# Order of the paired semaphore waits in the SP and Vector wait helpers and in the attention head's rope-partner matmul

A Trainium2 kernel in raw Bass, reviewed for correctness before it was run.

## The reference

~~~python
import math
import jax, jax.numpy as jnp
from jax import lax
import numpy as np
D_MODEL = 1024
BATCH = 1
SEQ = 512
DEPTH = 1
HG_HEADS = 4
HG_KDIM = 128
HG_VDIM = 128
HG_WIDTH = HG_HEADS * HG_VDIM
HG_FDIM = HG_HEADS * HG_KDIM
HG_CHUNK = 64
ATT_HEADS = 4
ATT_HEAD_DIM = 128
ATT_WIDTH = ATT_HEADS * ATT_HEAD_DIM
IDX_HEADS = 8
IDX_DIM = 64
INDEX_TOPK_MAX = 256
QUERY_BLOCK = 128
D_MIX = HG_WIDTH + ATT_WIDTH
ROPE_THETA = 500000.0
ROPE_FRACTION = 4
D_FF = -(-8 * D_MODEL // (3 * 256)) * 256
N_MOD = 6
EPS = 1e-6
IN_SIZES = (HG_FDIM, HG_FDIM, HG_WIDTH, HG_WIDTH,
            ATT_WIDTH, ATT_WIDTH, ATT_WIDTH,
            IDX_HEADS * IDX_DIM, IDX_DIM, IDX_HEADS)
D_IN = sum(IN_SIZES)
kernel_name = "hymba_hgrn2_dsa_block"
def rmsnorm(x, gain):
    xf = x.astype(jnp.float32)
    y = xf * lax.rsqrt(jnp.mean(xf * xf, axis=-1, keepdims=True) + EPS)
    return (y * gain.astype(jnp.float32)).astype(x.dtype)
def layernorm(x, w, b):
    xf = x.astype(jnp.float32)
    mu = jnp.mean(xf, axis=-1, keepdims=True)
    var = jnp.mean(jnp.square(xf - mu), axis=-1, keepdims=True)
    y = (xf - mu) * lax.rsqrt(var + EPS)
    return (y * w.astype(jnp.float32) + b.astype(jnp.float32)).astype(x.dtype)
def partial_rope(x, positions):
    d = x.shape[-1]
    rot = d // ROPE_FRACTION
    half = rot // 2
    inv_freq = ROPE_THETA ** (-jnp.arange(half, dtype=jnp.float32) / half)
    ang = positions.astype(jnp.float32)[..., None] * inv_freq
    cos = jnp.cos(ang)[:, :, None, :]
    sin = jnp.sin(ang)[:, :, None, :]
    xf = x.astype(jnp.float32)
    x1, x2, xp = xf[..., :half], xf[..., half:rot], xf[..., rot:]
    out = jnp.concatenate([x1 * cos - x2 * sin, x2 * cos + x1 * sin, xp], axis=-1)
    return out.astype(x.dtype)
def hgrn2_mixer(q, f_raw, i, g_out, lower_bound, out_norm):
    B, T, _ = q.shape
    nc = T // HG_CHUNK
    dt = q.dtype
    qf = jax.nn.silu(q.astype(jnp.float32)) * HG_KDIM ** -0.5
    f = lower_bound + (1.0 - lower_bound) * jax.nn.sigmoid(f_raw.astype(jnp.float32))
    k = 1.0 - f
    logf = jnp.log(f)
    def chunks(a, d):
        return a.reshape(B, nc, HG_CHUNK, HG_HEADS, d).transpose(1, 0, 3, 2, 4)
    qc, kc = chunks(qf, HG_KDIM), chunks(k, HG_KDIM)
    gc = jnp.cumsum(chunks(logf, HG_KDIM), axis=3)
    vc = chunks(i.astype(jnp.float32), HG_VDIM)
    causal = jnp.tril(jnp.ones((HG_CHUNK, HG_CHUNK), dtype=bool))
    def step(S, inp):
        qb, kb, vb, gb = inp
        o_inter = jnp.einsum('bhtk,bhkv->bhtv', qb * jnp.exp(gb), S)
        diff = gb[:, :, :, None, :] - gb[:, :, None, :, :]
        decay = jnp.exp(jnp.where(causal[None, None, :, :, None], diff, -jnp.inf))
        A = jnp.einsum('bhtk,bhsk,bhtsk->bhts', qb, kb, decay)
        o_intra = jnp.einsum('bhts,bhsv->bhtv', A, vb)
        g_last = gb[:, :, -1]
        S_new = jnp.exp(g_last)[..., None] * S + jnp.einsum(
            'bhsk,bhsv->bhkv', kb * jnp.exp(g_last[:, :, None, :] - gb), vb)
        return S_new, o_inter + o_intra
    S0 = jnp.zeros((B, HG_HEADS, HG_KDIM, HG_VDIM), jnp.float32)
    _, o = lax.scan(step, S0, (qc, kc, vc, gc))
    o = o.transpose(1, 0, 3, 2, 4).reshape(B, T, HG_HEADS, HG_VDIM)
    o = o * lax.rsqrt(jnp.mean(o * o, axis=-1, keepdims=True) + EPS)
    o = o * out_norm.astype(jnp.float32).reshape(HG_HEADS, HG_VDIM)
    o = o.reshape(B, T, HG_WIDTH) * jax.nn.silu(g_out.astype(jnp.float32))
    return o.astype(dt)
def dsa_mixer(q, k, v, q_idx, k_idx, w_idx, positions, k_norm_w, k_norm_b):
    B, T, _ = q.shape
    topk = min(INDEX_TOPK_MAX, T // 4)
    nb = T // QUERY_BLOCK
    q = partial_rope(q.reshape(B, T, ATT_HEADS, ATT_HEAD_DIM), positions)
    k = partial_rope(k.reshape(B, T, ATT_HEADS, ATT_HEAD_DIM), positions)
    v = v.reshape(B, T, ATT_HEADS, ATT_HEAD_DIM)
    q_idx = partial_rope(q_idx.reshape(B, T, IDX_HEADS, IDX_DIM), positions)
    k_idx = layernorm(k_idx, k_norm_w, k_norm_b)
    k_idx = partial_rope(k_idx[:, :, None, :], positions)[:, :, 0, :]
    w_idx = w_idx * (IDX_HEADS ** -0.5 * IDX_DIM ** -0.5)
    key_pos = jnp.arange(T, dtype=jnp.int32)
    gather = jax.vmap(lambda a, ix: a[ix])
    scale = ATT_HEAD_DIM ** -0.5
    def to_blocks(a):
        return a.reshape(B, nb, QUERY_BLOCK, *a.shape[2:]).swapaxes(0, 1)
    def block(args):
        qi, wi, qb, tq = args
        s = jnp.einsum('bqhd,bsd->bqhs', qi, k_idx)
        score = jnp.einsum('bqh,bqhs->bqs', wi, jax.nn.relu(s)).astype(jnp.float32)
        score = jnp.where(key_pos[None, None, :] <= tq[None, :, None], score, -jnp.inf)
        _, idx = lax.top_k(score, topk)
        valid = idx <= tq[None, :, None]
        ks = gather(k, idx)
        vs = gather(v, idx)
        logits = jnp.einsum('bqhd,bqkhd->bhqk', qb, ks).astype(jnp.float32) * scale
        logits = jnp.where(valid[:, None], logits, -jnp.inf)
        p = jax.nn.softmax(logits, axis=-1).astype(vs.dtype)
        return jnp.einsum('bhqk,bqkhd->bqhd', p, vs)
    o = lax.map(block, (to_blocks(q_idx), to_blocks(w_idx), to_blocks(q),
                        key_pos.reshape(nb, QUERY_BLOCK)))
    return o.swapaxes(0, 1).reshape(B, T, ATT_WIDTH)
def setup_inputs(seed: int = 0) -> dict:
    key = jax.random.key(seed)
    ks = jax.random.split(key, 20)
    nrm = lambda k, shape, s: jax.random.normal(k, shape, jnp.float32) * s
    gain = lambda k, shape: 1.0 + 0.02 * jax.random.normal(k, shape, jnp.float32)
    x = nrm(ks[0], (BATCH, SEQ, D_MODEL), 1.0)
    c = nrm(ks[1], (BATCH, D_MODEL), 1.0)
    positions = (jnp.arange(SEQ, dtype=jnp.int32)[None, :]
                 + jax.random.randint(ks[2], (BATCH, 1), 0, 4096, dtype=jnp.int32))
    return {
        "x": x,
        "c": c,
        "positions": positions,
        "w_ada": nrm(ks[3], (DEPTH, D_MODEL, N_MOD * D_MODEL), 0.5 * D_MODEL ** -0.5),
        "b_ada": nrm(ks[4], (DEPTH, N_MOD * D_MODEL), 0.01),
        "norm_pre_mix": gain(ks[5], (DEPTH, D_MODEL)),
        "norm_post_mix": gain(ks[6], (DEPTH, D_MODEL)),
        "norm_pre_ffn": gain(ks[7], (DEPTH, D_MODEL)),
        "norm_post_ffn": gain(ks[8], (DEPTH, D_MODEL)),
        "w_in": nrm(ks[9], (DEPTH, D_MODEL, D_IN), D_MODEL ** -0.5),
        "hgrn_lower_bound": nrm(ks[10], (DEPTH + 1, HG_FDIM), 1.0),
        "hgrn_out_norm": gain(ks[11], (DEPTH, HG_WIDTH)),
        "idx_k_norm_w": gain(ks[12], (DEPTH, IDX_DIM)),
        "idx_k_norm_b": nrm(ks[13], (DEPTH, IDX_DIM), 0.02),
        "w_out": nrm(ks[14], (DEPTH, D_MIX, D_MODEL), D_MIX ** -0.5),
        "w_ffn_in": nrm(ks[15], (DEPTH, D_MODEL, 2 * D_FF), D_MODEL ** -0.5),
        "w_ffn_out": nrm(ks[16], (DEPTH, D_FF, D_MODEL), D_FF ** -0.5),
    }
def reference(x, c, positions, w_ada, b_ada, norm_pre_mix, norm_post_mix, norm_pre_ffn,
              norm_post_ffn, w_in, hgrn_lower_bound, hgrn_out_norm, idx_k_norm_w, idx_k_norm_b,
              w_out, w_ffn_in, w_ffn_out):
    split_points = np.cumsum(IN_SIZES)[:-1].tolist()
    lb_all = jnp.cumsum(jax.nn.softmax(hgrn_lower_bound.astype(jnp.float32), axis=0), axis=0)
    for layer in range(DEPTH):
        mod = jax.nn.silu(c) @ w_ada[layer] + b_ada[layer]
        sh_m, sc_m, gt_m, sh_f, sc_f, gt_f = [m[:, None, :] for m in jnp.split(mod, N_MOD, axis=-1)]
        h = rmsnorm(x, norm_pre_mix[layer]) * (1.0 + sc_m) + sh_m
        proj = h @ w_in[layer]
        (hq, hf, hi, hg, aq, ak, av, iq, ik, iw) = jnp.split(proj, split_points, axis=-1)
        o_hg = hgrn2_mixer(hq, hf, hi, hg, lb_all[layer], hgrn_out_norm[layer])
        o_att = dsa_mixer(aq, ak, av, iq, ik, iw, positions,
                          idx_k_norm_w[layer], idx_k_norm_b[layer])
        y = jnp.concatenate([o_hg, o_att], axis=-1) @ w_out[layer]
        x = x + gt_m * rmsnorm(y, norm_post_mix[layer])
        h = rmsnorm(x, norm_pre_ffn[layer]) * (1.0 + sc_f) + sh_f
        gate, up = jnp.split(h @ w_ffn_in[layer], 2, axis=-1)
        y = (jax.nn.silu(gate) * up) @ w_ffn_out[layer]
        x = x + gt_f * rmsnorm(y, norm_post_ffn[layer])
    return x
_drawn_inputs = setup_inputs
def setup_inputs(seed=0):
    import zlib
    import numpy as np
    out = dict(_drawn_inputs(seed))
    spreads = {}
    factors = {'b_ada': 3.092,
     'norm_pre_mix': 4.832,
     'norm_post_mix': 8.0,
     'norm_pre_ffn': 22.583,
     'norm_post_ffn': 35.699,
     'hgrn_out_norm': 8.0,
     'idx_k_norm_w': 8.0,
     'idx_k_norm_b': 8.0}
    for name, (base, spread) in spreads.items():
        noise = np.random.default_rng([zlib.crc32(name.encode()), seed]).standard_normal(out[name].shape)
        drawn = base * np.exp(spread * noise) if base else spread * noise
        out[name] = __import__('jax').numpy.asarray(drawn.astype(out[name].dtype))
    for name, factor in factors.items():
        out[name] = (out[name] * factor).astype(out[name].dtype)
    return out
~~~

## The kernel before

This version passed the check below.

Parts that the change does not touch are left out, as marked.

~~~python
from contextlib import ExitStack
import numpy as np
import concourse.bass as bass
from concourse import mybir
P = 128
D_MODEL = 1024
SEQ = 512
HG_HEADS = 4
ATT_HEADS = 4
HEAD = 128
IDX_HEADS = 8
IDX_DIM = 64
TOPK = min(256, SEQ // 4)
D_FF = -(-8 * D_MODEL // (3 * 256)) * 256
ROPE_THETA = 500000.0
EPS = 1e-6
KT = D_MODEL // P
TT = SEQ // P
FT = D_FF // P
COL_Q, COL_F, COL_I, COL_G = 0, 512, 1024, 1536
COL_AQ, COL_AK, COL_AV, COL_IQ, COL_IK = 2048, 2560, 3072, 3584, 4096
IK_COLS = IDX_DIM + IDX_HEADS
D_IN = COL_IK + IK_COLS
G_IDX, G_HG, G_ATT, G_OUT, G_FIN, G_FOUT = 0, 5, 21, 33, 41, 85
N_GROUPS = G_FOUT + FT
U_HG, U_ATT, U_OUT, U_FIN, U_FOUT = (1, 1, 1, 2), (5, 5, 5), (9, 9), (13, 13, 9, 6), (24, 24)
LEVELS = 10
ROUNDS = TOPK // 8
NEG = -1e30
TAKEN = -3e38
C_BADA, C_C, C_PRE_MIX, C_POST_MIX, C_PRE_FFN, C_POST_FFN, C_ONORM, C_LB = 0, 48, 56, 64, 72, 80, 88, 92
N_PRM = 100
def build(nc, x, c, positions, w_ada, b_ada, norm_pre_mix, norm_post_mix, norm_pre_ffn, norm_post_ffn, w_in,
          hgrn_lower_bound, hgrn_out_norm, idx_k_norm_w, idx_k_norm_b, w_out, w_ffn_in, w_ffn_out, rope_const, out):
    f32, f32r, u32, i32 = mybir.dt.float32, mybir.dt.float32r, mybir.dt.uint32, mybir.dt.int32
    ALU, ACT = mybir.AluOpType, mybir.ActivationFunctionType
    ds = bass.ds
    ctx = ExitStack()
    with ctx:
        def sb(name, cols, dt=f32, parts=P):
            return ctx.enter_context(nc.sbuf_tensor(name, [parts, cols], dt))
        def sem(name):
            return ctx.enter_context(nc.semaphore(name))
# ... lines 44 to 67 left out
        gate_cols = sb("gate_cols", 2 * KT)
        hg_par = sb("hg_par", 3 * HG_HEADS)
        hp = sb("hp", 3)
        lb_diff = sb("lb_diff", HG_HEADS)
        eps = sb("eps", 1)
        w_tok = sb("w_tok", IDX_HEADS * TT)
        ss, rstd = sb("ss", 16), sb("rstd", 8)
        top8 = sb("top8", 24)
        mx, nmx, rs, ri = sb("mx", TT), sb("nmx", TT), sb("rs", TT), sb("ri", TT)
        def part(t, at, n=SEQ):
            return t[:, at:at + n]
        f_, q_sig, q_raw, g_sig, g_raw, q_f, k_b, tot, i_t, i_tok, o_sq, o_rstd, o_n = (
            part(act, n * SEQ) for n in range(13))
        att_hg = act[:, 13 * SEQ:13 * SEQ + 2560]
        at_diag = att_hg.rearrange("p (c x) -> p c x", x=SEQ + P)[:, :, 0:P]
        xn = part(act, 0, TT * D_MODEL)
        h32 = [part(act, 4096), part(act, 4608)]
        junk = part(act, 5120, 1024)
        y_tmp = [part(act, 6144), part(act, 6656)]
        diag = part(act, 0, 2048)
        ang = [part(act, 7168 + SEQ * n) for n in range(4)]
        pos_i = part(act, 9216)
        xr = part(res, 0, TT * D_MODEL)
        iq = part(res, 0, 2048)
        ik, ikw, r_tmp = part(res, 2048), part(res, 2560), part(res, 3072)
        relu = [part(res, 3584), part(res, 4096)]
        r_tmp2 = part(res, 4608)
        pt = part(res, 0, 2048)
        aq, ak, av, av_tok = part(res, 2048), part(res, 2560), part(res, 3072), part(res, 3584)
        p_off = [4096, 4224, 4480, 4864]
        probs = [part(res, p_off[t], P * (t + 1)) for t in range(TT)]
        gate_mix, gate_ffn = part(score, 0, 1024), part(res, 4096, 1024)
        s_off = [None, 0, 256, 640]
        b_off = [0, 128, 384, 768]
        sc_t = [None] + [part(score, s_off[t], P * (t + 1)) for t in range(1, TT)]
        bias_t = [part(bias, b_off[t], P * (t + 1)) for t in range(TT)]
        cos_h, sin_h, cos_i, sin_i = (part(rope, n * SEQ) for n in range(4))
        silu_g = [part(adaw[0], 0), part(adaw[0], SEQ)]
        ps = [ctx.enter_context(nc.psum_tensor(f"ps{b}", [P, SEQ], f32)) for b in range(8)]
        const_step, consts = sem("const_step"), sem("consts")
        prm_loaded, x_loaded, pos_loaded = sem("prm_loaded"), sem("x_loaded"), sem("pos_loaded")
        x_again = sem("x_again")
        prm_mm, prm_ok, silu_ok, lbd_ok, lb_ok = sem("prm_mm"), sem("prm_ok"), sem("silu_ok"), sem("lbd_ok"), sem("lb_ok")
        small = sem("small")
        ada_loaded = [sem(f"ada_loaded{s}") for s in range(2)]
        ada_used, mod_ok, scale_ok = sem("ada_used"), sem("mod_ok"), sem("scale_ok")
        w_loaded = [sem(f"w_loaded{s}") for s in range(4)]
        hi_ok, lo_ok, group_done = sem("hi_ok"), sem("lo_ok"), sem("group_done")
        acc_free = [sem(f"acc_free{b}") for b in range(2)]
        ang_step, sin_ok = sem("ang_step"), sem("sin_ok")
        ss_ok, ln_ok, rstd_ok, xn_ok = sem("ss_ok"), sem("ln_ok"), sem("rstd_ok"), sem("xn_ok")
        xt_mm, h32_ok, hhi_ok, hlo_ok = sem("xt_mm"), sem("h32_ok"), sem("hhi_ok"), sem("hlo_ok")
        idx_raw, idx_swap, idx_t, idx_ok = sem("idx_raw"), sem("idx_swap"), sem("idx_t"), sem("idx_ok")
        ikm_mm, ikc_ok, iksq_ok, ikv_mm, ikln, ikr_ok = (sem(n) for n in (
            "ikm_mm", "ikc_ok", "iksq_ok", "ikv_mm", "ikln", "ikr_ok"))
        ikn_step, ikn_ok, ikd_mm, ik_ok, wt_mm, wt_ok = (sem(n) for n in (
            "ikn_step", "ikn_ok", "ikd_mm", "ik_ok", "wt_mm", "wt_ok"))
        sc_mm, sc_relu, sc_acc, causal_ok = sem("sc_mm"), sem("sc_relu"), sem("sc_acc"), sem("causal_ok")
        top_max, top_rep, bias_ok = sem("top_max"), sem("top_rep"), sem("bias_ok")
        f_sig, f_ok, hp_ok, q_ok, i_raw, iv_mm, iv_ok, g_ok, gs_ok = (sem(n) for n in (
            "f_sig", "f_ok", "hp_ok", "q_ok", "i_raw", "iv_mm", "iv_ok", "g_ok", "gs_ok"))
        lvl_ready, lvl_mm, lvl_out, tot_ok = sem("lvl_ready"), sem("lvl_mm"), sem("lvl_out"), sem("tot_ok")
        o_mm, osq_ok, oss_mm, oln_ok, ors_ok, on_ok, hg_out = (sem(n) for n in (
            "o_mm", "osq_ok", "oss_mm", "oln_ok", "ors_ok", "on_ok", "hg_out"))
        a_raw, a_swap, a_t, a_rope, v_mm, v_ok = (sem(n) for n in ("a_raw", "a_swap", "a_t", "a_rope", "v_mm", "v_ok"))
        lg_mm, lg_ok, nm_ok, exp_ok, ri_ok, p_ok, pt_mm, pt_ok, pv_mm, att_out = (sem(n) for n in (
            "lg_mm", "lg_ok", "nm_ok", "exp_ok", "ri_ok", "p_ok", "pt_mm", "pt_ok", "pv_mm", "att_out"))
        gc_ok, diag_ok, gate_mm, gate_ok = sem("gc_ok"), sem("diag_ok"), sem("gate_mm"), sem("gate_ok")
        xs_hi, xs_ok = sem("xs_hi"), sem("xs_ok")
        ysq_ok, yss_ok, yln_ok, yrs_ok, yt_ok, res_ok = (sem(n) for n in (
            "ysq_ok", "yss_ok", "yln_ok", "yrs_ok", "yt_ok", "res_ok"))
        silu_done, act_ok = [sem(f"silu_done{v}") for v in range(2)], [sem(f"act_ok{v}") for v in range(2)]
        stored = sem("stored")
        block = ctx.enter_context(nc.Block())
        def idx_slot(n):
            return (n + 3) % 4, (1 if n == 4 else 0)
        @block.sync
        def _(sp):
            def wait_apart(s, value):
                sp.wait_ge(s, value)
                sp.wait_ge(x_loaded, 16)
            rows = [(C_BADA, b_ada, 48), (C_C, c, 8), (C_PRE_MIX, norm_pre_mix, 8), (C_POST_MIX, norm_post_mix, 8),
                    (C_PRE_FFN, norm_pre_ffn, 8), (C_POST_FFN, norm_post_ffn, 8), (C_ONORM, hgrn_out_norm, 4)]
            for at, src, n in rows:
                sp.dma_start(prm_rows[at:at + n, :], src.rearrange("o (n p) -> (o n) p", p=P)).then_inc(prm_loaded, 16)
            sp.dma_start(prm_rows[C_LB:C_LB + 8, :],
                         hgrn_lower_bound.rearrange("o (n p) -> (o n) p", p=P)).then_inc(prm_loaded, 16)
            for t in range(TT):
                sp.dma_start(xr[:, t * D_MODEL:(t + 1) * D_MODEL], x[0, t * P:(t + 1) * P, :]).then_inc(x_loaded, 16)
            def load_ada(cc, slot, wait=None):
                if wait is not None:
                    wait_apart(ada_used, wait)
                sp.dma_start(adaw[slot][:, :].rearrange("p (k n) -> p k n", k=KT),
                             w_ada[0].rearrange("(k p) n -> p k n", p=P)[:, :, ds(cc * 256, 256)]
                             ).then_inc(ada_loaded[slot], 16)
            load_ada(0, 0)
            load_ada(1, 1)
            sp.dma_start(pos_i[:, :].bitcast(i32), positions.broadcast_to([P, SEQ])).then_inc(pos_loaded, 16)
            sp.dma_start(rc[:, :], rope_const).then_inc(pos_loaded, 16)
            sp.dma_start(knorm[0:IDX_DIM, 0:1], idx_k_norm_w.rearrange("o p -> p o")).then_inc(pos_loaded, 16)
            sp.dma_start(knorm[0:IDX_DIM, 1:2], idx_k_norm_b.rearrange("o p -> p o")).then_inc(pos_loaded, 16)
            with sp.Fori(1, 4) as i:
                load_ada(2 * i, 0, 2 * i - 1)
                load_ada(2 * i + 1, 1, 2 * i)
            def load_cols(src, col, n, slot):
                sp.dma_start(w_raw[slot][:, 0:KT * n].rearrange("p (k n) -> p k n", k=KT),
                             src[0].rearrange("(k p) n -> p k n", p=P)[:, :, ds(col, n)]).then_inc(w_loaded[slot], 16)
            def load_rows(src, k, slot):
                sp.dma_start(w_raw[slot][:, :], src[0][ds(k * P, P), :]).then_inc(w_loaded[slot], 16)
            for n in range(5):
                if n == 4:
                    sp.wait_ge(lo_ok, 1)
                    load_cols(w_in, COL_IK, IK_COLS, 3)
                else:
                    load_cols(w_in, COL_IQ + n * P, P, idx_slot(n)[0])
            hg_cols = (COL_F, COL_Q, COL_I, COL_G)
            def load_hg(h, j):
                wait_apart(lo_ok, h * 4 + (j + 2))
                load_cols(w_in, h * P + hg_cols[j], P, j)
            def load_att(h, j):
                wait_apart(lo_ok, h * 3 + (19 + j))
                load_cols(w_in, h * P + (COL_AQ, COL_AK, COL_AV)[j], P, j)
            def hg_pass(h, last):
                load_ada(h * 4 + 8, 0, h * 4 + 7)
                load_ada(h * 4 + 9, 1, h * 4 + 8)
                load_hg(h, 2)
                load_hg(h, 3)
                for j in range(2):
                    if last:
                        load_att(0, j)
                    else:
                        load_hg(h + 1, j)
                load_ada(h * 4 + 10, 0, h * 4 + 9)
                load_ada(h * 4 + 11, 1, h * 4 + 10)
            load_hg(0, 0)
            load_hg(0, 1)
            with sp.Fori(0, HG_HEADS - 1) as h:
                hg_pass(h, False)
            hg_pass(HG_HEADS - 1, True)
            load_att(0, 2)
            with sp.Fori(1, ATT_HEADS) as h:
                for j in range(3):
                    load_att(h, j)
            with sp.Fori(0, 4) as i:
                for u in range(2):
                    wait_apart(lo_ok, i * 2 + (32 + u))
                    load_rows(w_out, i * 2 + u, u)
            sp.wait_ge(att_out, ATT_HEADS)
            for t in range(TT):
                sp.dma_start(xr[:, t * D_MODEL:(t + 1) * D_MODEL], x[0, t * P:(t + 1) * P, :]).then_inc(x_again, 16)
            with sp.Fori(0, FT // 2) as i:
                for u, (tile, half) in enumerate(((0, 0), (0, 1), (1, 0), (1, 1))):
                    wait_apart(lo_ok, i * 4 + (40 + min(u, 1)))
                    load_cols(w_ffn_in, i * 256 + (half * D_FF + tile * P), P, u)
            with sp.Fori(0, FT // 2) as i:
                for u in range(2):
                    wait_apart(lo_ok, i * 2 + (84 + u))
                    load_rows(w_ffn_out, i * 2 + u, u)
            for t in range(TT):
                sp.wait_ge(res_ok, 8 + 2 * (t + 1))
                sp.dma_start(out[0, t * P:(t + 1) * P, :], xr[:, t * D_MODEL:(t + 1) * D_MODEL]).then_inc(stored, 16)
            sp.wait_ge(stored, 16 * TT)
        @block.gpsimd
        def _(pool):
# ... lines 232 to 256 left out
            for n in range(7):
# ... lines 258 to 264 left out
                step(pool.affine_select(out=m, in_=m, compare_op=ALU.is_ge, fill=0.0, base=h - 1,
                                        pattern=[[2 * h, nb], [0, 2 * h]], channel_multiplier=-1))
            pool.memset(top8[:, :], 0.0).then_inc(consts, 1)
            def split_lo(g, slot, n=1024):
                pool.wait_ge(hi_ok, g + 1)
# ... lines 270 to 289 left out
        def _(sc):
# ... lines 291 to 303 left out
            def row_stats(seen):
                for t in range(TT):
                    if seen == 0:
                        sc.wait_ge(x_loaded, 16 * TT)
                    else:
                        sc.wait_ge(res_ok, 2 * (t + 1))
# ... lines 310 to 318 left out
            def norm_hi(seen):
                for k in range(KT):
                    sc.wait_ge(h32_ok, KT * seen + k + 1)
                    sc.activation(h_hi[:, k * SEQ:(k + 1) * SEQ], h32[k % 2], ACT.Copy).then_inc(hhi_ok, 1)
            sc.wait_ge(consts, 1)
            row_stats(0)
            split_hi(3, 0, None)
# ... lines 326 to 370 left out
                sc.wait_ge(group_done, g + 4)
                sc.activation(g_sig, ps[0][:, :], ACT.Sigmoid)
                sc.activation(g_raw, ps[0][:, :], ACT.Copy).then_inc(g_ok, 1)
                split_hi(1, h + (U_HG[1] + 1), h * 4 + 7)
                nc.scalar.preload_act_table_set("natural_log_exp_and_others")
                sc.wait_ge(iv_mm, h + 1)
                sc.activation(i_tok, ps[6][:, :], ACT.Copy).then_inc(iv_ok, 1)
                sc.wait_ge(o_mm, h + 1)
                sc.activation(o_sq, ps[7][:, :], ACT.Square).then_inc(osq_ok, 1)
                sc.wait_ge(oss_mm, h + 1)
                sc.activation(o_rstd, ps[6][:, :], ACT.Ln, scale=1.0 / HEAD, bias=eps[:, :]).then_inc(oln_ok, 1)
                sc.wait_ge(oln_ok, h + 1)
                sc.activation(o_rstd, o_rstd, ACT.Exp, scale=-0.5).then_inc(ors_ok, 1)
            with sc.Fori(0, ATT_HEADS) as h:
                for j, dst in enumerate((aq, ak, av)):
                    sc.wait_ge(group_done, h * 3 + (G_ATT + j + 1))
                    sc.activation(dst, ps[(1, 0, 1)[j]][:, :], ACT.Copy).then_inc(a_raw, 1)
                    if j == 0:
                        split_hi(2, h + U_ATT[2], h * 3 + 21)
                    else:
                        split_hi(j - 1, h + (U_ATT[j - 1] + 1), h * 3 + (G_ATT + j))
                sc.wait_ge(v_mm, h + 1)
                sc.activation(av_tok, ps[6][:, :], ACT.Copy).then_inc(v_ok, 1)
                def put_pt(t):
                    sc.wait_ge(pt_mm, h * 4 + (t + 1))
                    sc.activation(pt.rearrange("p (s t) -> p s t", s=TT)[:, 0:t + 1, t * P:(t + 1) * P],
                                  ps[4 + t % 2][:, 0:P * (t + 1)].rearrange("p (s t) -> p s t", s=t + 1),
                                  ACT.Copy).then_inc(pt_ok, 1)
                for t in range(TT):
                    sc.wait_ge(nm_ok, h * 4 + (t + 1))
                    sc.activation(probs[t], probs[t], ACT.Exp, bias=nmx[:, t:t + 1], scale=float(HEAD ** -0.5),
                                  accum_out=rs[:, t:t + 1]).then_inc(exp_ok, 1)
                    if t >= 2:
                        put_pt(t - 2)
                put_pt(2)
                put_pt(3)
            for n in range(4):
                sc.wait_ge(gate_mm, 4 * n + 4)
                sc.activation((gate_mix if n < 2 else gate_ffn)[:, (n % 2) * SEQ:(n % 2 + 1) * SEQ], ps[n][:, :],
                              ACT.Copy).then_inc(gate_ok, 1)
            def row_phase(i, prefetch, g0, uses):
                for u in range(2):
                    if prefetch:
                        split_hi(u, i + (uses[u] + 1), i * 2 + (g0 + u + 1))
            def y_stats(seen):
                for b in range(8):
                    sc.wait_ge(group_done, (G_FIN, N_GROUPS)[seen])
                    if b or seen:
                        sc.wait_ge(ysq_ok, 8 * seen + b)
                    sc.activation(junk[:, 0:SEQ], ps[b][:, :], ACT.Square,
                                  accum_out=ss[:, 8 + b:9 + b]).then_inc(ysq_ok, 1)
                sc.wait_ge(yss_ok, seen + 1)
                sc.activation(rstd[:, 4:8], ss[:, 4:8], ACT.Ln, scale=1.0 / D_MODEL, bias=eps[:, :]).then_inc(yln_ok, 1)
                sc.wait_ge(yln_ok, seen + 1)
                sc.activation(rstd[:, 4:8], rstd[:, 4:8], ACT.Exp, scale=-0.5).then_inc(yrs_ok, 1)
            with sc.Fori(0, 3) as i:
                row_phase(i, True, G_OUT, U_OUT)
            split_hi(0, U_FIN[0], G_OUT + 7)
            split_hi(1, U_FIN[1], G_OUT + 8)
            y_stats(0)
            row_stats(1)
            norm_hi(1)
            with sc.Fori(0, FT // 2) as i:
                for u in range(4):
                    if u % 2 == 0:
                        sc.wait_ge(group_done, i * 4 + (G_FIN + u + 1))
                        sc.activation(silu_g[u // 2], ps[u][:, :], ACT.Silu).then_inc(silu_done[u // 2], 1)
                    if u < 2:
                        split_hi(u + 2, i + U_FIN[u + 2], i * 4 + (G_FIN + u - 1))
                    else:
                        split_hi(u - 2, i + (U_FIN[u - 2] + 1), i * 4 + (G_FIN + u - 1))
            nc.scalar.preload_act_table_set("natural_log_exp_and_others")
            with sc.Fori(0, FT // 2 - 1) as i:
                row_phase(i, True, G_FOUT, U_FOUT)
            y_stats(1)
        @block.vector
        def _(ve):
            V = nc.vector
            def wait_apart(s, value):
                ve.wait_ge(s, value)
                ve.wait_ge(prm_ok, 1)
            ve.wait_ge(prm_mm, 1)
            V.tensor_copy(prm[:, :], ps[6][:, 0:N_PRM]).then_inc(prm_ok, 1)
            ve.wait_ge(prm_ok, 1)
            V.tensor_tensor(lb_diff[:, :], prm[:, C_LB:C_LB + 4], prm[:, C_LB + 4:C_LB + 8],
                            ALU.subtract).then_inc(lbd_ok, 1)
            hpv = hg_par[:, :].rearrange("p (h n) -> p h n", n=3)
            V.tensor_copy(hpv[:, :, 2], prm[:, C_ONORM:C_ONORM + 4])
            ve.wait_ge(lb_ok, 1)
            V.tensor_scalar(hpv[:, :, 0], hpv[:, :, 1], -1.0, 1.0, ALU.mult, ALU.add).then_inc(small, 1)
            two_pi = 2 * np.pi
            c1 = float(np.float32(6.28125))
            c2 = float(np.float32(np.round((two_pi - c1) * 2 ** 20) / 2 ** 20))
            c3 = float(np.float32(two_pi - c1 - c2))
            steps = [0]
            def astep(ins):
                steps[0] += 1
                ins.then_inc(ang_step, 1)
                ve.wait_ge(ang_step, steps[0])
            ve.wait_ge(pos_loaded, 64)
            pos = q_f
            astep(V.tensor_copy(pos, pos_i[:, :].bitcast(i32)))
            for kind in range(2):
                a, turns = ang[2 * kind + 1], ang[2 * kind]
                astep(V.tensor_scalar(a, pos, rc[:, 2 * kind:2 * kind + 1], None, ALU.mult))
                astep(V.tensor_scalar(turns, a, float(1 / two_pi), None, ALU.mult))
                astep(V.tensor_scalar(turns, turns, float(1.5 * 2 ** 23), None, ALU.add))
                astep(V.tensor_scalar(turns, turns, float(1.5 * 2 ** 23), None, ALU.subtract))
                for piece in (c1, c2, c3):
                    astep(V.scalar_tensor_tensor(out=a, in0=turns, scalar=-piece, in1=a, op0=ALU.mult, op1=ALU.add))
                astep(V.tensor_scalar(turns, a, float(np.pi / 2), None, ALU.add))
                astep(V.tensor_scalar(k_b, turns, float(np.pi), -two_pi, ALU.is_gt, ALU.mult))
                astep(V.tensor_tensor(turns, turns, k_b, ALU.add))
                astep(V.tensor_scalar(turns, turns, 3.1415925, -3.1415925, ALU.min, ALU.max))
                astep(V.tensor_scalar(a, a, rc[:, 2 * kind + 1:2 * kind + 2], None, ALU.mult))
                astep(V.tensor_scalar(a, a, 3.1415925, -3.1415925, ALU.min, ALU.max))
            def norm(seen, shift_at, scale_cols):
                ve.wait_ge(rstd_ok, seen + 1)
                for t in range(TT):
                    V.tensor_scalar(xn[:, t * D_MODEL:(t + 1) * D_MODEL], xr[:, t * D_MODEL:(t + 1) * D_MODEL],
                                    rstd[:, t:t + 1], None, ALU.mult).then_inc(xn_ok, 1)
                if seen == 0:
                    ve.wait_ge(ada_used, 8)
                    V.tensor_tensor(mod[:, 0:16], ps[7][:, 0:16], prm[:, 0:16], ALU.add).then_inc(mod_ok, 1)
                    ve.wait_ge(mod_ok, 1)
                    V.scalar_tensor_tensor(out=scale_mix[:, :], in0=mod[:, 8:16], scalar=1.0,
                                           in1=prm[:, C_PRE_MIX:C_PRE_MIX + KT], op0=ALU.add,
                                           op1=ALU.mult).then_inc(scale_ok, 1)
                    ve.wait_ge(scale_ok, 1)
                for k in range(KT):
                    n = KT * seen + k
                    ve.wait_ge(xt_mm, n + 1)
                    if k >= 2:
                        ve.wait_ge(hlo_ok, n - 1)
                    V.tensor_scalar(h32[k % 2], ps[2 + k % 2][:, :], scale_cols[:, k:k + 1],
                                    mod[:, shift_at + k:shift_at + k + 1], ALU.mult, ALU.add).then_inc(h32_ok, 1)
                    ve.wait_ge(hhi_ok, n + 1)
                    V.tensor_tensor(h_lo[:, k * SEQ:(k + 1) * SEQ], h32[k % 2],
                                    h_hi[:, k * SEQ:(k + 1) * SEQ].bitcast(f32), ALU.subtract).then_inc(hlo_ok, 1)
            norm(0, 0, scale_mix)
            ve.wait_ge(sin_ok, 4)
            def rotate(dst, partner, cos, sin, n, t1, t2):
                V.tensor_tensor(t1, dst, cos, ALU.mult)
                V.tensor_tensor(t2, partner, sin, ALU.mult).then_inc(idx_t, 1)
                ve.wait_ge(idx_t, n + 1)
                V.tensor_tensor(dst, t1, t2, ALU.add).then_inc(idx_ok, 1)
            for n in range(4):
                ve.wait_ge(idx_swap, n + 1)
                if n:
                    ve.wait_ge(idx_ok, n)
                rotate(iq[:, n * SEQ:(n + 1) * SEQ], ps[6][:, :], cos_i, sin_i, n, r_tmp, r_tmp2)
            kd = slice(0, IDX_DIM)
            ve.wait_ge(ikm_mm, 1)
            ve.wait_ge(idx_ok, 4)
            V.scalar_tensor_tensor(out=r_tmp[kd, :], in0=ps[6][kd, :], scalar=-1.0 / IDX_DIM, in1=ikw[kd, :],
                                   op0=ALU.mult, op1=ALU.add).then_inc(ikc_ok, 1)
            ve.wait_ge(ikr_ok, 1)
            ve.wait_ge(ikc_ok, 1)
            V.tensor_tensor(r_tmp[kd, :], r_tmp[kd, :], relu[1][kd, :], ALU.mult).then_inc(ikn_step, 1)
            ve.wait_ge(ikn_step, 1)
# ... lines 531 to 713 left out
        def _(te):
# ... lines 715 to 739 left out
            te.wait_ge(prm_loaded, 16 * 8)
            te.wait_ge(consts, 1)
            nc.tensor.transpose(ps[6][:, 0:N_PRM], prm_rows[0:N_PRM, :], ident[0:N_PRM, 0:N_PRM]).then_inc(prm_mm, 1)
            te.wait_ge(silu_ok, 1)
# ... lines 744 to 779 left out
            te.wait_ge(acc_free[0], 3)
            for t in range(TT):
                last = mm(ps[7][:, t * IDX_HEADS:(t + 1) * IDX_HEADS], ikw[IDX_DIM:IK_COLS, t * P:(t + 1) * P],
                          ident[IDX_DIM:IK_COLS, IDX_DIM:IK_COLS], start=True, stop=True)
            last.then_inc(wt_mm, 1)
            te.wait_ge(idx_ok, 4)
            mm(ps[6][kd, :], ones[kd, kd], ikw[kd, :], start=True, stop=True).then_inc(ikm_mm, 1)
            te.wait_ge(iksq_ok, 1)
            te.wait_ge(ikc_ok, 1)
            mm(ps[6][kd, :], ones[kd, kd], relu[0][kd, :], start=True, stop=True).then_inc(ikv_mm, 1)
            te.wait_ge(ikn_ok, 1)
            mm(ps[6][kd, :], swap_idx[kd, kd], r_tmp[kd, :], start=True, stop=True).then_inc(idx_swap, 1)
            te.wait_ge(idx_ok, 5)
            mm(ps[6][:, :], dup[kd, :], r_tmp[kd, :], start=True, stop=True).then_inc(ikd_mm, 1)
            te.wait_ge(ik_ok, 1)
            n = 0
            for t in range(1, TT):
                for h in range(IDX_HEADS):
                    rows = slice(IDX_DIM * (h % 2), IDX_DIM * (h % 2) + IDX_DIM)
                    if n >= 4:
                        te.wait_ge(sc_relu, n - 3)
                    mm(ps[2 + n % 4][:, 0:P * (t + 1)], iq[rows, (h // 2) * SEQ + t * P:(h // 2) * SEQ + (t + 1) * P],
                       ik[rows, 0:P * (t + 1)], start=True, stop=True).then_inc(sc_mm, 1)
                    n += 1
            te.wait_ge(sc_relu, 24)
            with te.Fori(0, HG_HEADS) as h:
                g = h * 4 + G_HG
                def level(st):
                    te.wait_ge(lvl_ready, h * LEVELS + (st + 1))
                    if st >= 2:
                        te.wait_ge(lvl_out, h * LEVELS + (st - 1))
                    bank = ps[2 + st % 2]
                    if st < 8:
                        for t in range(TT):
                            tt = slice(t * P, (t + 1) * P)
                            last = mm(bank[:, tt], k_b[:, tt], q_f[:, tt], start=True, stop=True)
                    elif st == 8:
                        for b in range(2):
                            last = mm(bank[:, b * P:(b + 1) * P], k_b[:, 2 * b * P:(2 * b + 1) * P],
                                      q_f[:, (2 * b + 1) * P:(2 * b + 2) * P], start=True, stop=True)
                    else:
                        for b in range(2):
                            last = mm(bank[:, b * 2 * P:(b + 1) * 2 * P], k_b[:, b * P:(b + 1) * P],
                                      q_f[:, 2 * P:4 * P], start=True, stop=True)
                    last.then_inc(lvl_mm, 1)
                feature_group(g, 0, 1)
                feature_group(g + 1, 1, 0)
                te.wait_ge(f_sig, h + 1)
                feature_group(g + 2, 2, 1, ks=range(0, 4))
                level(0)
                feature_group(g + 2, 2, 1, ks=range(4, 8), wait=False)
                level(1)
                te.wait_ge(q_ok, h + 1)
                feature_group(g + 3, 3, 0, ks=range(0, 4))
                level(2)
                feature_group(g + 3, 3, 0, ks=range(4, 8), wait=False)
                te.wait_ge(i_raw, h + 1)
                for t in range(TT):
                    last = nc.tensor.transpose(ps[6][:, t * P:(t + 1) * P], i_t[:, t * P:(t + 1) * P], ident[:, :])
                last.then_inc(iv_mm, 1)
                level(3)
                for cc in range(4):
                    ada_chunk(cc % 2, h * 2 + (4 + cc // 2), 5, 2 * cc)
                    level(4 + cc)
                level(8)
                level(9)
                te.wait_ge(iv_ok, h + 1)
                te.wait_ge(lvl_out, h * LEVELS + LEVELS)
                for s in range(TT):
                    last = mm(ps[7][:, s * P:SEQ], i_tok[:, s * P:(s + 1) * P], att_hg[:, s * SEQ + s * P:(s + 1) * SEQ],
                              start=(s == 0), stop=(s == TT - 1))
                last.then_inc(o_mm, 1)
                te.wait_ge(osq_ok, h + 1)
                mm(ps[6][:, :], ones[:, :], o_sq, start=True, stop=True).then_inc(oss_mm, 1)
                te.wait_ge(g_ok, h + 1)
            te.wait_ge(hg_out, HG_HEADS)
            with te.Fori(0, ATT_HEADS) as h:
                g = h * 3 + G_ATT
                def partner(n, src):
                    te.wait_ge(a_raw, h * 3 + (n + 1))
                    if n:
                        te.wait_ge(a_rope, h * 2 + n)
                    te.wait_ge(consts, 1)
                    mm(ps[6][0:32, :], swap_head[:, :], src[0:32, :], start=True, stop=True).then_inc(a_swap, 1)
                def logits(t):
                    if t >= 2:
                        te.wait_ge(lg_ok, h * 4 + (t - 1))
                    mm(ps[2 + t % 2][:, 0:P * (t + 1)], aq[:, t * P:(t + 1) * P], ak[:, 0:P * (t + 1)], start=True,
                       stop=True).then_inc(lg_mm, 1)
                feature_group(g, 0, 1)
                feature_group(g + 1, 1, 0)
                partner(0, aq)
                feature_group(g + 2, 2, 1, ks=range(0, 4))
                partner(1, ak)
                feature_group(g + 2, 2, 1, ks=range(4, 8), wait=False)
                te.wait_ge(a_rope, h * 2 + 2)
                logits(0)
                logits(1)
                te.wait_ge(a_raw, h * 3 + 3)
                for t in range(TT):
                    last = nc.tensor.transpose(ps[6][:, t * P:(t + 1) * P], av[:, t * P:(t + 1) * P], ident[:, :])
                last.then_inc(v_mm, 1)
                logits(2)
                logits(3)
                for t in range(TT):
                    te.wait_ge(p_ok, h * 4 + (t + 1))
                    if t >= 2:
                        te.wait_ge(pt_ok, h * 4 + (t - 1))
                    for s in range(t + 1):
                        last = nc.tensor.transpose(ps[4 + t % 2][:, s * P:(s + 1) * P], probs[t][:, s * P:(s + 1) * P],
                                                   ident[:, :])
                    last.then_inc(pt_mm, 1)
                te.wait_ge(v_ok, h + 1)
                for t in range(TT):
                    te.wait_ge(pt_ok, h * 4 + (t + 1))
                    for s in range(t + 1):
                        last = mm(ps[7][:, t * P:(t + 1) * P], av_tok[:, s * P:(s + 1) * P],
                                  pt[:, s * SEQ + t * P:s * SEQ + (t + 1) * P], start=(s == 0), stop=(s == t))
                    last.then_inc(pv_mm, 1)
            te.wait_ge(diag_ok, 16)
            for n in range(16):
                mm(ps[n // 4][:, (n % 4) * P:(n % 4 + 1) * P], ones[:, :], diag[:, n * P:(n + 1) * P], start=True,
                   stop=True).then_inc(gate_mm, 1)
            te.wait_ge(gate_ok, 4)
            te.wait_ge(att_out, ATT_HEADS)
            def out_pass(i, first, last_one, g0, c0):
                for u in range(2):
                    last = row_group(i * 2 + (g0 + u), u, first and u == 0, last_one and u == 1, i * 2 + (c0 + u + 1))
            out_pass(0, True, False, G_OUT, 0)
            with te.Fori(1, 3) as i:
                out_pass(i, False, False, G_OUT, 0)
            out_pass(3, False, True, G_OUT, 0)
            te.wait_ge(res_ok, 8)
            transpose_x(1)
            te.wait_ge(hlo_ok, 2 * KT)
            def fin_pass(i, first):
                for u in range(4):
                    if not first:
                        te.wait_ge(act_ok[u // 2], i)
                    feature_group(i * 4 + (G_FIN + u), u, u)
            fin_pass(0, True)
            with te.Fori(1, FT // 2) as i:
                fin_pass(i, False)
            for v in range(2):
                te.wait_ge(act_ok[v], FT // 2)
            out_pass(0, True, False, G_FOUT, 8)
            with te.Fori(1, FT // 2 - 1) as i:
                out_pass(i, False, False, G_FOUT, 8)
            out_pass(FT // 2 - 1, False, True, G_FOUT, 8)
_INS = ["x", "c", "positions", "w_ada", "b_ada", "norm_pre_mix", "norm_post_mix", "norm_pre_ffn", "norm_post_ffn",
        "w_in", "hgrn_lower_bound", "hgrn_out_norm", "idx_k_norm_w", "idx_k_norm_b", "w_out", "w_ffn_in", "w_ffn_out"]
def rope_constants():
    rc = np.zeros((P, 4), np.float32)
    rc[:, 1] = rc[:, 3] = 1.0
    for at, dim in ((0, HEAD), (2, IDX_DIM)):
        half = dim // 8
        freq = (np.float32(ROPE_THETA) ** (-np.arange(half, dtype=np.float32) / np.float32(half))).astype(np.float32)
        for start in range(0, P, dim):
            for j in range(half):
                rc[start + j, at:at + 2] = freq[j], -1.0
                rc[start + half + j, at:at + 2] = freq[j], 1.0
    return rc
def kernel(**inputs):
# ... lines 943 to 948 left out
    for name, a in given.items():
        arrays[f"in_{name}"] = a
        args.append(nc.dram_tensor(f"in_{name}", a.shape, mybir.dt.from_np(a.dtype), kind="ExternalInput").ap())
    out = nc.dram_tensor("out_0", (1, SEQ, D_MODEL), mybir.dt.float32, kind="ExternalOutput").ap()
# ... lines 953 to 956 left out
~~~

## The change

The change touches three places that wait on two or more semaphores before one instruction: `wait_apart` on the SP queue, `wait_apart` on the Vector engine, and `partner` on the Tensor engine. The change puts the fixed-threshold wait (`x_loaded`, `prm_ok`, `consts`) first and the per-trip wait last. Each instruction still starts only after the same set of conditions holds. The wait that really gates a trip now stands next to the instruction it gates.

~~~diff
--- before.py
+++ after.py
@@ -143,10 +143,10 @@
             return (n + 3) % 4, (1 if n == 4 else 0)
         @block.sync
         def _(sp):
             def wait_apart(s, value):
+                sp.wait_ge(x_loaded, 16)
                 sp.wait_ge(s, value)
-                sp.wait_ge(x_loaded, 16)
             rows = [(C_BADA, b_ada, 48), (C_C, c, 8), (C_PRE_MIX, norm_pre_mix, 8), (C_POST_MIX, norm_post_mix, 8),
                     (C_PRE_FFN, norm_pre_ffn, 8), (C_POST_FFN, norm_post_ffn, 8), (C_ONORM, hgrn_out_norm, 4)]
             for at, src, n in rows:
                 sp.dma_start(prm_rows[at:at + n, :], src.rearrange("o (n p) -> (o n) p", p=P)).then_inc(prm_loaded, 16)
@@ -446,10 +446,10 @@
         @block.vector
         def _(ve):
             V = nc.vector
             def wait_apart(s, value):
+                ve.wait_ge(prm_ok, 1)
                 ve.wait_ge(s, value)
-                ve.wait_ge(prm_ok, 1)
             ve.wait_ge(prm_mm, 1)
             V.tensor_copy(prm[:, :], ps[6][:, 0:N_PRM]).then_inc(prm_ok, 1)
             ve.wait_ge(prm_ok, 1)
             V.tensor_tensor(lb_diff[:, :], prm[:, C_LB:C_LB + 4], prm[:, C_LB + 4:C_LB + 8],
@@ -855,12 +855,12 @@
             te.wait_ge(hg_out, HG_HEADS)
             with te.Fori(0, ATT_HEADS) as h:
                 g = h * 3 + G_ATT
                 def partner(n, src):
+                    te.wait_ge(consts, 1)
                     te.wait_ge(a_raw, h * 3 + (n + 1))
                     if n:
                         te.wait_ge(a_rope, h * 2 + n)
-                    te.wait_ge(consts, 1)
                     mm(ps[6][0:32, :], swap_head[:, :], src[0:32, :], start=True, stop=True).then_inc(a_swap, 1)
                 def logits(t):
                     if t >= 2:
                         te.wait_ge(lg_ok, h * 4 + (t - 1))
~~~

## The check

The check is the build for the chip, then a run in the instruction-level simulator with its race detector on. The run must end, and the outputs must be finite and agree with the reference within bounds. The ways it can end:

A. it passes
B. a data race: two accesses to the same memory (SBUF, PSUM or DRAM) that nothing orders, a PSUM bank conflict among them
C. a semaphore race: a wait that different increments can meet, or an increment or clear that is not ordered with a wait and can change what the wait sees
D. deadlock or hang: instructions wait on each other for ever, whether the build finds the cycle, the simulator stops, or the run times out
E. NaN or inf turns up in an output or on the way
F. wrong values: finite, but they differ from the reference by more than the check allows
G. a read of memory that was never written or still holds another tile's data, or an access out of bounds
H. the build refuses the kernel: no space, an operand or instruction that the hardware rules do not allow, or a check of the builder such as low-precision accumulation
I. the chip stops the program with an error

## The review, before the run

The change adds no increment, removes no wait and moves no address. In each place the instruction still follows the conjunction of the same conditions. What can differ is when each semaphore is sampled and what is already ordered at that moment.

**Tensor, `partner`.** `te.wait_ge(consts, 1)` now precedes `a_raw` and `a_rope`. The Tensor engine already waited on `consts` before the parameter transpose. The one increment shown is `pool.memset(top8[:, :], 0.0).then_inc(consts, 1)`, so the wait passes at once. The matmul into `ps[6][0:32, :]` still follows `a_raw >= h*3+n+1` and, for n=1, `a_rope >= h*2+1`. Safe.

**Vector, `wait_apart`.** `prm_ok` has one visible increment, on the Vector engine's own `tensor_copy`, and the engine waits for it straight afterwards. Every later `prm_ok` wait is already met and already ordered. Safe.

**SP, deadlock.** The four `x` loads are issued with no wait before them, so `x_loaded >= 16` must come true. Thresholds on `ada_used` and `lo_ok` are unchanged. No new cycle.

**SP, data.** Slot reuse is guarded by `ada_used` for `adaw` and by `lo_ok` for `w_raw`. Both waits still precede the DMA, so neither buffer gains a hazard. Numerics are untouched.

**SP, semaphore.** This place deserves the least trust. `x_loaded` is raised by four DMAs: `for t in range(TT): sp.dma_start(xr[...], x[...]).then_inc(x_loaded, 16)`. The total is 64, and the helper waits for 16.

The Trainium skill's DMA page says that engines finish independently and DMAs are unordered even on one queue. It also says that two DMAs in flight on one semaphore can jointly fill a threshold. The value 16 can therefore be one whole load, any of the four, or four engine completions from each.

The first call is `load_ada(2 * i, 0, 2 * i - 1)` at i=1. Before it, SP has only issued `prm_rows`, the four `x` loads, two `adaw` loads and the four `pos_loaded` loads. It has waited on nothing.

In the old order, SP first waited for `ada_used >= 1`:
- That comes from the Tensor engine's first modulation chunk, after `te.wait_ge(silu_ok, 1)`.
- `silu_ok` should come from ScalarE, whose visible program begins `sc.wait_ge(consts, 1)` and `row_stats(0)`.
- `row_stats(0)` holds `sc.wait_ge(x_loaded, 16 * TT)`.
- The earlier version passed, so all 64 increments likely happen before SP looks at `x_loaded`. The partial threshold is then unambiguous.

In the new order nothing comes before the sample, so four concurrent +16 increments race with a wait for 16.

The rest of the kernel avoids this form. `row_stats` waits for `16 * TT` even inside its per-tile loop. `prm_loaded` is awaited at 16*8 and `pos_loaded` at 64. `w_loaded` and `ada_loaded` have one semaphore per slot. No other visible DMA wait takes part of an in-flight set.

No data depends on this wait, so values would be right. The race detector judges the semaphore itself, and this is a wait that different increments can meet.

**Second suspicion.** The name `wait_apart` suggests the constant wait once kept a register-valued threshold away from an instruction with a register address. The new order puts them side by side, as in `wait_apart(lo_ok, h * 4 + (j + 2))` before a `ds(col, n)` load. Register waits directly before static matmuls already pass, as in `logits`. Nothing shown says a dynamic DMA refuses one, but a build refusal cannot be closed off.

Chances: A 0.29, B 0.03, C 0.40, D 0.05, E 0.01, F 0.02, G 0.01, H 0.17, I 0.02.

Forecast: C.

## The result

The version failed with a semaphore race.

~~~text
SemaphoreRace: SP (I-3324) waits for semaphore $103 x_loaded >= 16, which can be met by SP (I-60) (incremented it to 16) and also by SP (I-63) (incremented it to 64): on hardware the wait may pass after either.
~~~

## The repair

A later version passed the same check. Against the failing version:

~~~diff
--- before.py
+++ after.py
@@ -132,26 +132,27 @@
         a_raw, a_swap, a_t, a_rope, v_mm, v_ok = (sem(n) for n in ("a_raw", "a_swap", "a_t", "a_rope", "v_mm", "v_ok"))
         lg_mm, lg_ok, nm_ok, exp_ok, ri_ok, p_ok, pt_mm, pt_ok, pv_mm, att_out = (sem(n) for n in (
             "lg_mm", "lg_ok", "nm_ok", "exp_ok", "ri_ok", "p_ok", "pt_mm", "pt_ok", "pv_mm", "att_out"))
         gc_ok, diag_ok, gate_mm, gate_ok = sem("gc_ok"), sem("diag_ok"), sem("gate_mm"), sem("gate_ok")
         xs_hi, xs_ok = sem("xs_hi"), sem("xs_ok")
         ysq_ok, yss_ok, yln_ok, yrs_ok, yt_ok, res_ok = (sem(n) for n in (
             "ysq_ok", "yss_ok", "yln_ok", "yrs_ok", "yt_ok", "res_ok"))
         silu_done, act_ok = [sem(f"silu_done{v}") for v in range(2)], [sem(f"act_ok{v}") for v in range(2)]
         stored = sem("stored")
+        sp_waits, ve_waits, te_waits = sem("sp_waits"), sem("ve_waits"), sem("te_waits")
         block = ctx.enter_context(nc.Block())
         def idx_slot(n):
             return (n + 3) % 4, (1 if n == 4 else 0)
         @block.sync
         def _(sp):
             def wait_apart(s, value):
-                sp.wait_ge(x_loaded, 16)
                 sp.wait_ge(s, value)
+                sp.sem_inc(sp_waits, 1)
             rows = [(C_BADA, b_ada, 48), (C_C, c, 8), (C_PRE_MIX, norm_pre_mix, 8), (C_POST_MIX, norm_post_mix, 8),
                     (C_PRE_FFN, norm_pre_ffn, 8), (C_POST_FFN, norm_post_ffn, 8), (C_ONORM, hgrn_out_norm, 4)]
             for at, src, n in rows:
                 sp.dma_start(prm_rows[at:at + n, :], src.rearrange("o (n p) -> (o n) p", p=P)).then_inc(prm_loaded, 16)
             sp.dma_start(prm_rows[C_LB:C_LB + 8, :],
                          hgrn_lower_bound.rearrange("o (n p) -> (o n) p", p=P)).then_inc(prm_loaded, 16)
             for t in range(TT):
                 sp.dma_start(xr[:, t * D_MODEL:(t + 1) * D_MODEL], x[0, t * P:(t + 1) * P, :]).then_inc(x_loaded, 16)
             def load_ada(cc, slot, wait=None):
@@ -441,20 +442,20 @@
                         split_hi(u - 2, i + (U_FIN[u - 2] + 1), i * 4 + (G_FIN + u - 1))
             nc.scalar.preload_act_table_set("natural_log_exp_and_others")
             with sc.Fori(0, FT // 2 - 1) as i:
                 row_phase(i, True, G_FOUT, U_FOUT)
             y_stats(1)
         @block.vector
         def _(ve):
             V = nc.vector
             def wait_apart(s, value):
-                ve.wait_ge(prm_ok, 1)
                 ve.wait_ge(s, value)
+                ve.sem_inc(ve_waits, 1)
             ve.wait_ge(prm_mm, 1)
             V.tensor_copy(prm[:, :], ps[6][:, 0:N_PRM]).then_inc(prm_ok, 1)
             ve.wait_ge(prm_ok, 1)
             V.tensor_tensor(lb_diff[:, :], prm[:, C_LB:C_LB + 4], prm[:, C_LB + 4:C_LB + 8],
                             ALU.subtract).then_inc(lbd_ok, 1)
             hpv = hg_par[:, :].rearrange("p (h n) -> p h n", n=3)
             V.tensor_copy(hpv[:, :, 2], prm[:, C_ONORM:C_ONORM + 4])
             ve.wait_ge(lb_ok, 1)
             V.tensor_scalar(hpv[:, :, 0], hpv[:, :, 1], -1.0, 1.0, ALU.mult, ALU.add).then_inc(small, 1)
@@ -850,22 +851,22 @@
                               start=(s == 0), stop=(s == TT - 1))
                 last.then_inc(o_mm, 1)
                 te.wait_ge(osq_ok, h + 1)
                 mm(ps[6][:, :], ones[:, :], o_sq, start=True, stop=True).then_inc(oss_mm, 1)
                 te.wait_ge(g_ok, h + 1)
             te.wait_ge(hg_out, HG_HEADS)
             with te.Fori(0, ATT_HEADS) as h:
                 g = h * 3 + G_ATT
                 def partner(n, src):
-                    te.wait_ge(consts, 1)
                     te.wait_ge(a_raw, h * 3 + (n + 1))
                     if n:
                         te.wait_ge(a_rope, h * 2 + n)
+                    te.sem_inc(te_waits, 1)
                     mm(ps[6][0:32, :], swap_head[:, :], src[0:32, :], start=True, stop=True).then_inc(a_swap, 1)
                 def logits(t):
                     if t >= 2:
                         te.wait_ge(lg_ok, h * 4 + (t - 1))
                     mm(ps[2 + t % 2][:, 0:P * (t + 1)], aq[:, t * P:(t + 1) * P], ak[:, 0:P * (t + 1)], start=True,
                        stop=True).then_inc(lg_mm, 1)
                 feature_group(g, 0, 1)
                 feature_group(g + 1, 1, 0)
                 partner(0, aq)
~~~

## Which parts matter

Each of these was run through the same check:

- only the part of the repair at lines 141 to 141 (from `block = ctx.enter_context(nc.Block())`) of the failing version: failed with a semaphore race, as before
- only the part of the repair at lines 859 to 859 (from `te.wait_ge(consts, 1)`) of the failing version: failed with a semaphore race, as before
- the repair without its part at lines 147 to 149 (from `sp.wait_ge(x_loaded, 16)`) of the failing version: failed with a semaphore race, as before
- the repair without its part at lines 450 to 452 (from `ve.wait_ge(prm_ok, 1)`) of the failing version: passed the check
- the repair without its part at lines 859 to 859 (from `te.wait_ge(consts, 1)`) of the failing version: passed the check
- the repair without its part at lines 863 to 863 (from `mm(ps[6][0:32, :], swap_head[:, :], src[0:32, :], start=True, stop=Tru`) of the failing version: passed the check

## Why

The fault lies in the SP helper. The change made it `sp.wait_ge(x_loaded, 16)` first and `sp.wait_ge(s, value)` second.

`x_loaded` is raised by four DMAs, one per trip of `for t in range(TT)`, each with `.then_inc(x_loaded, 16)`. The semaphore therefore climbs to 64. Since no later line shown raises it again (the reload of `x` uses `x_again`), a wait for 16 asks for a quarter of the set.

SP issues its first loads in this order:
- eight `prm_rows` loads;
- the four `x` loads;
- `load_ada(0, 0)` and `load_ada(1, 1)`, which leave `wait=None` and so never call the helper;
- the four `pos_loaded` loads.

None of these is preceded by a wait. The first helper call is `load_ada(2 * i, 0, 2 * i - 1)` with i=1. In the failing version its first act is to sample `x_loaded` while all four increments may still be outstanding. Either one finished load or the whole set can satisfy the wait.

The message says this: `x_loaded >= 16` can be met by I-60, which took it to 16, and by I-63, which took it to 64. The values and the gap of three fit the first and last of four consecutive loads.

In the earlier order `ada_used >= 1` came first. `ada_used` follows modulation work on the Tensor engine, which waits for `silu_ok`. Something behind `ada_used >= 1` likely put all 64 increments before SP's sample. The lines that raise `silu_ok` and `ada_used` are left out, so this is inferred. The earlier version's pass agrees with that.

The cure is the repair at lines 147 to 149. It deletes the `x_loaded` wait, keeps `sp.wait_ge(s, value)`, and adds `sp.sem_inc(sp_waits, 1)`. The repair without this part failed as before, so this part is necessary. The declaration part at line 141 is needed only to name the new semaphores; alone it failed as before.

Deleting the wait cures the race and does not merely hide it. `adaw` reuse is guarded by `ada_used` and `w_raw` reuse by `lo_ok`. `row_stats(0)` waits for the full 64, and the Vector engine's visible read of `xr` in `norm` waits for `rstd_ok`, whose increment is left out. No wait on `sp_waits` is shown, so its increment orders nothing between engines.

The Vector and Tensor parts have nothing to do with the failure. The repair passed without its part at 450 to 452, without its part at 859, and without its part at 863. Removing only line 859's wait from the failing version failed as before. `prm_ok` and `consts` were already met and waited for on those engines.

The evidence leaves several things open:
- Dropping all the Vector and Tensor parts together was not run.
- Restoring the old order in SP alone, or raising the threshold to `16 * TT`, was not run. Either should remove the ambiguity.
- Whether `sp.sem_inc` is needed at all was not run.
- Which trip I-3324 belongs to is not shown by the message.

## On a chip

Probably no harm to the result on a chip: the wait could pass at different moments, but in the code shown no buffer relies on it, since `ada_used` and `lo_ok` guard the weight slots and `row_stats(0)` waits for all 64. The Trainium skill's DMA page says that two DMAs in flight on one semaphore can fill a partial count together, so code that did rely on such a wait could read stale data. No chip run is shown.

## The review in hindsight

The review named the fault, the place and the letter. The deciding step was to list what SP had done before the first helper call and conclude: "In the new order nothing comes before the sample, so four concurrent +16 increments race with a wait for 16." It compared the threshold of 16 with a total of 64. It also asked what had ordered the sample under the old sequence, instead of stopping at the fact that both orders form the same conjunction.

Its clearances of `prm_ok` and `consts` were borne out: the repair passed with either of those parts left out.

The build refusal it could not exclude did not happen. The repair without lines 450 to 452, and the repair without line 863, left the per-trip wait last in the Vector helper and right before the matmul on Tensor, and passed; the Vector helper's calls are not shown. On SP the report was the race, not a refusal.

## What to carry to other kernels

Swapping two waits on one engine need not be neutral when one takes a partial count of a semaphore that several DMAs raise: the other wait may have been what ordered all the increments before the sample. For each wait moved earlier, list the increments that may still be outstanding there, and check that the threshold names one definite state, such as the full total. The Vector and Tensor waits moved here named the one visible increment of a semaphore that the engine had already waited for, and the repair passed with either of them left in its moved place.
